# A change to a kernel

A Trainium2 kernel in Tile for eight cores. Each change is traced through the code before it is run; then its result is given, and at the end why.

## The inputs

From the reference program:

~~~python
D_MODEL = 1024
BATCH = 1
SEQ = 512
DEPTH = 2
GRID_W = 64
CTX_LEN = 256
Q_BLOCK = 128
ROPE_THETA = 10000.0
EPS = 1e-6
GQA_HEADS = 6
GQA_KV_HEADS = 2
GQA_HEAD_DIM = 64
GQA_WIDTH = GQA_HEADS * GQA_HEAD_DIM
DIFF_HEADS = 4
DIFF_QK_DIM = 32
DIFF_V_DIM = 64
DIFF_WIDTH = DIFF_HEADS * DIFF_V_DIM
MLA_HEADS = 6
MLA_NOPE = 64
MLA_ROPE = 32
MLA_V = 64
MLA_Q_RANK = 192
MLA_KV_RANK = 128
MLA_WIDTH = MLA_HEADS * MLA_V
MIX_WIDTH = GQA_WIDTH + DIFF_WIDTH + MLA_WIDTH
IN_SIZES = (
    GQA_HEADS * GQA_HEAD_DIM,
    GQA_KV_HEADS * GQA_HEAD_DIM,
    GQA_KV_HEADS * GQA_HEAD_DIM,
    2 * DIFF_HEADS * DIFF_QK_DIM,
    2 * DIFF_HEADS * DIFF_QK_DIM,
    DIFF_HEADS * DIFF_V_DIM,
    MLA_Q_RANK,
    MLA_KV_RANK,
    MLA_ROPE,
    GQA_WIDTH,
    DIFF_WIDTH,
    MLA_WIDTH,
)
IN_COLS = int(sum(IN_SIZES))
IN_SPLITS = tuple(int(s) for s in np.cumsum(IN_SIZES)[:-1])
DEEPNORM_ALPHA = (2.0 * DEPTH) ** 0.25
DEEPNORM_BETA = (8.0 * DEPTH) ** -0.25
def setup_float32(seed: int = 0) -> dict:
    key = jax.random.key(0)
    ks = jax.random.split(key, 21)
    def nrm(k, shape, s):
        return jax.random.normal(k, shape, jnp.float32) * s
    def gain(k, shape):
        return 1.0 + 0.02 * jax.random.normal(k, shape, jnp.float32)
    return {
        "x": nrm(ks[0], (BATCH, SEQ, D_MODEL), 1.0),
        "c": nrm(ks[1], (BATCH, D_MODEL), 1.0),
        "ctx": nrm(ks[2], (BATCH, CTX_LEN, D_MODEL), 1.0),
        "c_ctx": nrm(ks[3], (D_MODEL,), 1.0),
        "w_ada": nrm(ks[4], (DEPTH, D_MODEL, 3 * D_MODEL), 0.5 * D_MODEL ** -0.5),
        "b_ada": nrm(ks[5], (DEPTH, 3 * D_MODEL), 0.02),
        "w_in": nrm(ks[6], (DEPTH, D_MODEL, IN_COLS), D_MODEL ** -0.5),
        "gqa_q_g": gain(ks[7], (DEPTH, GQA_HEAD_DIM)),
        "gqa_k_g": gain(ks[8], (DEPTH, GQA_HEAD_DIM)),
        "diff_lq1": nrm(ks[9], (DEPTH, DIFF_QK_DIM), 0.1),
        "diff_lk1": nrm(ks[10], (DEPTH, DIFF_QK_DIM), 0.1),
        "diff_lq2": nrm(ks[11], (DEPTH, DIFF_QK_DIM), 0.1),
        "diff_lk2": nrm(ks[12], (DEPTH, DIFF_QK_DIM), 0.1),
        "diff_subln_g": gain(ks[13], (DEPTH, DIFF_V_DIM)),
        "mla_q_g": gain(ks[14], (DEPTH, MLA_Q_RANK)),
        "w_uq": nrm(ks[15], (DEPTH, MLA_Q_RANK, MLA_HEADS * (MLA_NOPE + MLA_ROPE)), MLA_Q_RANK ** -0.5),
        "mla_kv_g": gain(ks[16], (DEPTH, MLA_KV_RANK)),
        "w_ukv": nrm(ks[17], (DEPTH, MLA_KV_RANK, MLA_HEADS * (MLA_NOPE + MLA_V)), MLA_KV_RANK ** -0.5),
        "w_out": nrm(ks[18], (DEPTH, MIX_WIDTH, D_MODEL), DEEPNORM_BETA * MIX_WIDTH ** -0.5),
        "ln_g": gain(ks[19], (DEPTH, D_MODEL)),
        "ln_b": nrm(ks[20], (DEPTH, D_MODEL), 0.02),
    }
def setup_float32(seed=0):
    import zlib
    import numpy as np
    out = dict(_drawn_inputs(seed))
    spreads = {}
    factors = {'ctx': 6.198,
     'c_ctx': 3.474,
     'b_ada': 8.0,
     'gqa_q_g': 8.0,
     'gqa_k_g': 8.0,
     'diff_lq1': 8.0,
     'diff_lk1': 8.0,
     'diff_lq2': 8.0,
     'diff_lk2': 8.0,
     'diff_subln_g': 8.0,
     'mla_q_g': 8.0,
     'w_uq': 8.0,
     'mla_kv_g': 8.0,
     'w_ukv': 4.22}
    for name, (base, spread) in spreads.items():
        noise = np.random.default_rng([zlib.crc32(name.encode()), seed]).standard_normal(out[name].shape)
        drawn = base * np.exp(spread * noise) if base else spread * noise
        out[name] = __import__('jax').numpy.asarray(drawn.astype(out[name].dtype))
    for name, factor in factors.items():
        out[name] = (out[name] * factor).astype(out[name].dtype)
    return out
def setup_inputs():
    return {k: jnp.asarray(v).astype(jnp.bfloat16) for k, v in setup_float32(0).items()}
~~~

## The kernel

This version passes the check below. Parts that the changes do not touch are left out, as marked.

~~~python
import contextlib
import math
import numpy as np
import concourse.bass as bass
from concourse import mybir
F32 = mybir.dt.float32
BF = mybir.dt.bfloat16
FH = mybir.dt.float16
ALU = mybir.AluOpType
AF = mybir.ActivationFunctionType
AX = mybir.AxisListType
CORES = ("core_a", "core_b", "hbm")
ALPHA = 4.0 ** 0.25
EPS = 1e-6
SG, SD, SM = 64 ** -0.5, 32 ** -0.5, 96 ** -0.5
NT = 96
SRC = ((0, 64), (64, 96))
ET = mybir.EngineType
def input_shard_spec():
    return {
        "x": (None, CORES, None),
        "ctx": (None, CORES, None),
        "w_ada": (None, None, CORES),
        "b_ada": (None, CORES),
    }
def _rope_tables():
    out = np.zeros((8, NT, 256), np.float32)
    for r in range(8):
        for dim, base in ((64, 0), (32, 128)):
            half = dim // 2
            fr = (np.float32(10000.0) ** (-np.arange(0, half, 2, dtype=np.float32) / np.float32(half))).astype(np.float32)
            row = np.full((64,), r, np.float32)[:, None] * fr[None]
            col = np.arange(64, dtype=np.float32)[:, None] * fr[None]
            C = np.ones((NT, dim), np.float32)
            S = np.zeros((NT, dim), np.float32)
            C[:64] = np.concatenate([np.cos(row), np.cos(row), np.cos(col), np.cos(col)], 1)
            S[:64] = np.concatenate([-np.sin(row), np.sin(row), -np.sin(col), np.sin(col)], 1)
            out[r, :, base:base + dim] = C
            out[r, :, base + dim:base + 2 * dim] = S
        out[r, :, 192:256] = out[r, :, 128:192] * np.float32(SD)
    return out
def kernel(tc, ins, outs):
    nc = tc.nc
    V, A, G, T = nc.vector, nc.scalar, nc.gpsimd, nc.tensor
    groups = [list(range(8))]
    pid = nc.sync.partition_id()
    es = contextlib.ExitStack()
    cp = es.enter_context(tc.tile_pool(name="cp", bufs=1))
    wp = es.enter_context(tc.tile_pool(name="wp", bufs=1))
    lp = es.enter_context(tc.tile_pool(name="lp", bufs=1))
    sp = es.enter_context(tc.tile_pool(name="sp", bufs=3))
    ps = es.enter_context(tc.psum_pool(name="ps", bufs=2))
    def psA(name, dt=F32):
        return ps.tile([128, 2, 512 if dt == F32 else 1024], dt, name=name, tag="A")
    def psT(name, dt=F32):
        return ps.tile([128, 512 if dt == F32 else 1024], dt, name=name, tag="T", bufs=1)
    def psH(name, dt=F32):
        return ps.tile([128, 512 if dt == F32 else 1024], dt, name=name, tag="H", bufs=1)
    def psO(name, dt=F32):
        return ps.tile([128, 512 if dt == F32 else 1024], dt, name=name, tag="O")
    def allgather(triples, stream):
        with tc.collective(replica_groups=groups, shared_outs=[t[0] for t in triples], sems=len(triples),
                           stream=stream) as cc:
            for sem, (dst, src, pat, sizes) in zip(cc.sems, triples):
                cc.remote_dma_broadcast_einops(dst, src, remote_sem=sem, repeat=pat, **({"sizes": sizes} if sizes else {}))
            for sem, (dst, _, _, _) in zip(cc.sems, triples):
                cc.wait_inc(sem, 16, acquire=[dst])
    es.enter_context(tc.manual_schedule(engines={ET.PE, ET.DVE, ET.Activation, ET.SP}))
    A.preload_act_table_set("natural_log_exp_and_others")
    identf = cp.tile([128, 128], F32, name="identf")
    idt = nc.inline_tensor(np.eye(128, dtype=np.float32), "identc")
    c16 = cp.tile([16, 128], BF, name="c16")
    xb = cp.tile([NT, 1024], BF, name="xb")
    bada = cp.tile([128, 2, 3], BF, name="bada")
    tabs = cp.tile([NT, 256], F32, name="tabs")
    tabd = nc.inline_tensor(_rope_tables(), "ropetabs")
    C64, S64, C32, S32, C32s, S32s = (tabs[:, a:b] for a, b in
                                     ((0, 64), (64, 128), (128, 160), (160, 192), (192, 224), (224, 256)))
    SMALL = (("gqa_q_g", 64), ("gqa_k_g", 64), ("mla_q_g", 192), ("mla_kv_g", 128), ("diff_subln_g", 64),
             ("diff_lq1", 32), ("diff_lq2", 32), ("diff_lk1", 32), ("diff_lk2", 32))
    SOFF = {}
    off = 0
    for nm, n in SMALL:
        SOFF[nm] = (off, off + n)
        off += n
    srow = cp.tile([1, 2, 640], BF, name="srow")
    lnr = cp.tile([32, 128], BF, name="lnr")
    Wkv = wp.tile([128, 8, 1120], BF, name="Wkv")
    Wq = wp.tile([128, 8, 640], BF, name="Wq")
    Wg = wp.tile([128, 8, 1024], BF, name="Wg", tag="Wg")
    wuq = wp.tile([128, 2, 576], BF, name="wuq")
    wukv = wp.tile([128, 768], BF, name="wukv")
    wo = wp.tile([128, 8, 1024], BF, name="wo")
    win = [ins["w_in"][i].rearrange("(k p) c -> p k c", p=128) for i in range(2)]
    dma = nc.sync.dma_start
    def load_wada(i):
        w = wp.tile([128, 8, 384], BF, name=f"wada{i}", tag="wada")
        dma(out=w[:], in_=ins["w_ada"][i].rearrange("(k p) c -> p k c", p=128))
        return w
    def load_kv(i, k0, k1):
        dma(out=Wkv[:, k0:k1, 0:256], in_=win[i][:, k0:k1, 384:640])
        dma(out=Wkv[:, k0:k1, 256:1120], in_=win[i][:, k0:k1, 896:1760])
    def load_q(i):
        dma(out=Wq[:, :, 384:640], in_=win[i][:, :, 640:896])
        dma(out=Wq[:, :, 0:384], in_=win[i][:, :, 0:384])
    def load_g(i, a, b):
        dma(out=Wg[:, :, a:b], in_=win[i][:, :, 1760 + a:1760 + b])
    def load_ukv(i):
        dma(out=wuq[:, 0, :], in_=ins["w_uq"][i, 0:128, :])
        dma(out=wuq[0:64, 1, :], in_=ins["w_uq"][i, 128:192, :])
        dma(out=wukv[:], in_=ins["w_ukv"][i])
    def load_o(i):
        dma(out=wo[:], in_=ins["w_out"][i].rearrange("(k p) c -> p k c", p=128))
    def pace(after_ap, *tile_aps, eng=None):
        for ap in tile_aps:
            (A.copy if eng is A else (eng or G).tensor_copy)(ap, after_ap)
    dma(out=identf[:], in_=idt[:, :])
    dma(out=c16[0:8, :], in_=ins["c"][0, :].rearrange("(k p) -> k p", p=128))
    dma(out=c16[8:16, :], in_=ins["c_ctx"][:].rearrange("(k p) -> k p", p=128))
    dma(out=xb[0:64, :], in_=ins["x"][0])
    dma(out=xb[64:96, :], in_=ins["ctx"][0])
    wadas = [load_wada(0), None]
    dma(out=bada[:], in_=ins["b_ada"][:, :].rearrange("l (t p) -> p l t", p=128))
    load_kv(0, 0, 3)
    dma(out=tabs[:], in_=tabd[bass.ds(pid, 1)].rearrange("a t c -> (a t) c"))
    for j, nm in enumerate(("ln_g", "ln_b")):
        dma(out=lnr[j * 16:j * 16 + 16, :], in_=ins[nm][:, :].rearrange("l (k p) -> (l k) p", p=128))
    onesd = cp.tile([128, 128], FH, name="onesd")
    G.memset(onesd[:], 1.0 / 256)
    ones1 = cp.tile([1, NT], BF, name="ones1")
    G.memset(ones1[:], 1.0)
    onet = cp.tile([128, 1], F32, name="onet")
    G.memset(onet[:], 1.0)
    epst = cp.tile([128, 1], F32, name="epst")
    G.memset(epst[:], EPS)
    QG = cp.tile([128, 6 * NT], FH, name="QG")
    V.memset(QG[:], 0.0)
    QD = cp.tile([128, 8 * NT], FH, name="QD")
    mqTa = cp.tile([128, 2 * NT], FH, name="mqTa")
    mqTb = cp.tile([128, 2 * NT], FH, name="mqTb")
    QP = cp.tile([128, 6 * NT], FH, name="QP")
    KPE = cp.tile([128, 8, NT], FH, name="KPE")
    V.memset(mqTb[:], 0.0)
    V.memset(QP[:], 0.0)
    V.memset(KPE[96:128], 0.0)
    V.memset(wuq[64:128, 1, :], 0.0)
    V.memset(QD[:], 0.0)
    for nm, n in SMALL:
        a, b = SOFF[nm]
        nc.gpsimd.dma_start(out=srow[:, :, a:b], in_=ins[nm][:, :].rearrange("l n -> (l n)").rearrange("(o l n) -> o l n", o=1, l=2))
    identb = cp.tile([128, 128], BF, name="identb")
    V.tensor_copy(identb[:], identf[:])
    identh = cp.tile([128, 128], FH, name="identh")
    V.tensor_copy(identh[:], identf[:])
    wrm = cp.tile([128, 512], BF, name="wrm")
    V.memset(wrm[:], 0.0)
    def warm(n, bank=None):
        pw = (bank or psO)("pw")
        pw = pw[:, 0, :] if bank is psA else pw
        for _ in range(n):
            T.matmul(pw[:, 0:512], wrm[:, 0:128], wrm[:], start=True, stop=True)
    def split(src, hi, lo, eng=None):
        A.copy(hi, src)
        (eng or V).tensor_tensor(lo, src, hi, ALU.subtract)
    def rsqrt_act(out, in_, scale, p):
        A.activation(out, in_, AF.Ln, scale=scale, bias=epst[0:p, :])
        A.activation(out, out, AF.Exp, scale=-0.5)
    def sigmoid_act(out, in_, p):
        A.activation(out, in_, AF.Exp, scale=-1.0)
        A.activation(out, out, AF.Ln, bias=onet[0:p, :])
        A.activation(out, out, AF.Exp, scale=-1.0)
    pc = psT("pc", BF)
    T.transpose(pc[:, 0:16], c16[:], identb[0:16, 0:16])
    cf = cp.tile([128, 16], F32, name="cf")
    sigmoid_act(cf[:], pc[:, 0:16], 128)
    V.tensor_tensor(cf[:], cf[:], pc[:, 0:16], ALU.mult)
    csp = cp.tile([128, 2, 16], FH, name="csp")
    split(cf[:], csp[:, 0, :], csp[:, 1, :])
    cview = csp[:].rearrange("p h (s k) -> p k h s", s=2)
    mmine = [cp.tile([128, 3, 2], F32, name=f"mmine{i}") for i in range(2)]
    hold0 = {}
    def mod_mm(i):
        hold0[i] = pm = psH(f"pm{i}")
        for t in range(3):
            o = pm[:, t * 4:t * 4 + 4]
            for k in range(8):
                T.matmul(o, wadas[i][:, k, t * 128:(t + 1) * 128], cview[:, k], start=(k == 0), stop=(k == 7))
    def mod_ev(i):
        pmv = hold0[i][:, 0:12].rearrange("p (t h s) -> p t h s", h=2, s=2)
        msum = cp.tile([128, 3, 2], F32, name=f"msum{i}")
        V.tensor_tensor(msum[:], pmv[:, :, 0, :], bada[:, i, :].unsqueeze(2).to_broadcast([128, 3, 2]), ALU.add)
        V.tensor_tensor(mmine[i][:], pmv[:, :, 1, :], msum[:], ALU.add)
    def mod_gather(i):
        mall = cp.tile([128, 8, 6], F32, name=f"mall{i}")
        allgather([(mall[:], mmine[i][:].rearrange("p t s -> p (t s)"), "R p f -> S p R f", None)], f"m{i}")
        return mall
    def mod_views(i, mall):
        mall1 = cp.tile([128, 8, 6], F32, name=f"mallp{i}")
        V.tensor_scalar(mall1[:], mall[:], 1.0, None, ALU.add)
        v0, v1 = (t[:].rearrange("p r (t s) -> p s (r t)", s=2) for t in (mall, mall1))
        return (lambda a, b, s: v0[:, s, a:b], lambda a, b, s: v1[:, s, 8 + a:8 + b], lambda a, b, s: v0[:, s, 16 + a:16 + b])
    U = cp.tile([128, 8, NT], F32, name="U")
    Uh = cp.tile([128, 8, 2, NT], FH, name="Uh")
    def ln_mm(pst, k, n):
        T.matmul(pst[:, 0:2 * n], onesd[:], Uh[:, k, :, 0:n], start=(k == 0), stop=(k == 7))
    def ln_finish(pst, n):
        mu = sp.tile([128, NT], F32, name="mu", bufs=2)
        A.mul(mu[:, 0:n], pst[:, 0:n], 0.25)
        mu2 = sp.tile([128, NT], F32, name="mu2", bufs=2)
        V.tensor_tensor(mu2[:, 0:n], mu[:, 0:n], mu[:, 0:n], ALU.mult)
        va = sp.tile([128, NT], F32, name="va", bufs=2)
        V.scalar_tensor_tensor(va[:, 0:n], pst[:, n:2 * n], 4.0, mu2[:, 0:n], ALU.mult, ALU.subtract)
        V.tensor_scalar(va[:, 0:n], va[:, 0:n], 0.0, None, ALU.max)
        rs = sp.tile([128, NT], F32, name="rs", bufs=2)
        rsqrt_act(rs[:, 0:n], va[:, 0:n], 1.0, 128)
        return mu[:, 0:n], rs[:, 0:n]
    st = cp.tile([NT, 2, 6], F32, name="lnst")
    for c in range(2):
        V.bn_stats(st[:, c, :], xb[:, c * 512:(c + 1) * 512])
    mv = cp.tile([NT, 2], F32, name="lnmv")
    V.bn_aggr(mv[:], st[:].rearrange("p a b -> p (a b)"))
    rs0 = cp.tile([NT, 1], F32, name="rs0")
    rsqrt_act(rs0[:], mv[:, 1:2], 1.0, NT)
    xh = lp.tile([NT, 1024], F32, name="xh", tag="U2")
# ... lines 225 to 231 left out
    mod_ev(0)
    malls = [mod_gather(0), None]
    nrm = cp.tile([128, 8, NT], F32, name="nrm")
    pace(malls[0][0:1, 0, 0:1], Wkv[0:1, 3, 0:1])
# ... lines 236 to 240 left out
    def tables_mm(li, pcs):
        T.matmul(pcs[0:NT, 0:512], ones1[:], srow[:, li, 0:512], start=True, stop=True)
        return pcs
    def tables_mm2(li, pcl):
        T.matmul(pcl[0:NT, 0:128], ones1[:], srow[:, li, 512:640], start=True, stop=True)
        return pcl
    def make_tables(li, pcs):
        lam_init = 0.8 - 0.6 * math.exp(-0.3 * li)
        for nm, n in (("gCq", 64), ("gSq", 64), ("gCk", 64), ("gSk", 64), ("mqg", 192), ("kvg", 128), ("sub_g", 64)):
            tb[nm] = lp.tile([NT, n], F32, name=nm)
# ... lines 251 to 259 left out
    def make_tablesA(li, pcs):
        lam_init = 0.8 - 0.6 * math.exp(-0.3 * li)
        a, b = SOFF["mla_kv_g"]
        A.copy(tb["kvg"][:], pcs[0:NT, a:b])
        a, b = SOFF["mla_q_g"]
        A.mul(tb["mqg"][:], pcs[0:NT, a:b], SM)
        a, b = SOFF["diff_subln_g"]
        A.mul(tb["sub_g"][:], pcs[0:NT, a:b], 1.0 - lam_init)
    def make_tables2(li, pcl):
        lam_init = 0.8 - 0.6 * math.exp(-0.3 * li)
        tb["nlam"] = lp.tile([NT, 1], F32, name="nlam")
        lkv = sp.tile([NT, 64], F32, name="lkv", bufs=1)
        V.tensor_copy(lkv[:], pcl[0:NT, 64:128])
        lpr = sp.tile([NT, 2, 32], F32, name="lpr", bufs=1)
        V.tensor_tensor(lpr[:].rearrange("p a n -> p (a n)"), pcl[0:NT, 0:64], lkv[:], ALU.mult)
        ls = sp.tile([NT, 2], F32, name="ls")
        V.tensor_reduce(ls[:], lpr[:], AX.X, ALU.add)
        le = sp.tile([NT, 2], F32, name="le")
        A.activation(le[:], ls[:], AF.Exp)
        V.tensor_tensor(tb["nlam"][:], le[:, 1:2], le[:, 0:1], ALU.subtract)
        V.tensor_scalar(tb["nlam"][:], tb["nlam"][:], -lam_init, None, ALU.add)
    mods = [mod_views(0, malls[0]), None]
    hh_ = cp.tile([128, 8, NT], FH, name="hhi")
    hl_ = cp.tile([128, 8, NT], FH, name="hlo")
    hf = cp.tile([128, 8, NT], F32, name="hf")
    def make_h(md, src, c0, c1, ctx_eng):
        sh, sc, _ = md
        n = c1 - c0
        for s, (ta, tb_) in enumerate(SRC):
            e = ctx_eng if s else V
            w_ = tb_ - ta
            o = hf[:, c0:c1, ta:tb_]
            e.tensor_tensor(o, src[:, :, ta:tb_], sc(c0, c1, s).unsqueeze(2).to_broadcast([128, n, w_]), ALU.mult)
            e.tensor_tensor(o, o, sh(c0, c1, s).unsqueeze(2).to_broadcast([128, n, w_]), ALU.add)
        A.copy(hh_[:, c0:c1, :], hf[:, c0:c1, :])
        G.tensor_tensor(hl_[:, c0:c1, :], hf[:, c0:c1, :], hh_[:, c0:c1, :], ALU.subtract)
    lnT = cp.tile([128, 32], F32, name="lnT")
    ax = cp.tile([128, 8, NT], F32, name="ax")
    def rope(dst, z, Ct, St, H, D, n):
        q = D // 4
        t1 = sp.tile([NT, 384], F32, name="rt1", bufs=2)
        t2 = sp.tile([NT, 384], F32, name="rt2", bufs=2)
        v1 = t1[0:n, 0:H * D].rearrange("p (h d) -> p h d", d=D)
        V.tensor_tensor(v1, z.rearrange("p (h d) -> p h d", d=D), Ct[0:n].unsqueeze(1).to_broadcast([n, H, D]), ALU.mult)
        t2v = t2[0:n, 0:H * D].rearrange("p (h f a q) -> p a h f q", h=H, f=2, a=2)
        zv = z.rearrange("p (h f a q) -> p a h f q", h=H, f=2, a=2)
        Sv = St[0:n].rearrange("p (f a q) -> p a f q", f=2, a=2)
        for ab in range(2):
            V.tensor_tensor(t2v[:, ab], zv[:, 1 - ab], Sv[:, ab].unsqueeze(1).to_broadcast([n, H, 2, q]), ALU.mult)
        V.tensor_tensor(dst, t1[0:n, 0:H * D], t2[0:n, 0:H * D], ALU.add)
    def ssq(z, H, D, acc, n):
        junk = sp.tile([NT, 192], F32, name="junk", bufs=2)
        for h in range(H):
            A.activation(junk[0:n, 0:D], z[:, h * D:(h + 1) * D], AF.Square, accum_out=acc[:, h:h + 1])
    uqn = cp.tile([128, 2, 384], BF, name="uqn")
    wuk = cp.tile([128, 384], BF, name="wuk")
    hold = {}
    def weight_prep():
        G.tensor_copy(uqn[:].rearrange("p c (h d) -> p c h d", d=64),
                      wuq[:].rearrange("p c (h d) -> p c h d", d=96)[:, :, :, 0:64])
        pwk = psH("pwk", BF)
        for b in range(2):
            for j in range(3):
                T.transpose(pwk[b * 64:b * 64 + 64, j * 128:(j + 1) * 128],
                            wukv[:].rearrange("p (h d) -> p h d", d=128)[:, 2 * j + b, 0:64], identb[:])
        hold["pwk"] = pwk
    def weight_ev():
        A.copy(wuk[:], hold["pwk"][:, 0:384])
    for li in range(2):
# ... lines 329 to 345 left out
        def kv_mm(zt, c0, c1, k, stop):
            T.matmul(zt[:, 0:c1 - c0], hh_[:, k, :], Wkv[:, k, c0:c1], start=(k == 0), stop=stop)
# ... lines 348 to 360 left out
        mineA = lp.tile([NT, 384], FH, name="mineA")
        mineB = lp.tile([NT, nv], FH, name=f"mineB{li}", tag="mineB")
        KS = lp.tile([NT, 5, 128], FH, name="KS")
        KP = lp.tile([NT, 96], FH, name="KP")
        gk = lp.tile([NT, 128], F32, name="gk")
        kvn = lp.tile([NT, 128], F32, name="kvn")
        kpe = lp.tile([NT, 32], F32, name="kpe")
        mqn = lp.tile([NT, 192], F32, name="mqn")
        mqs = lp.tile([NT, 2, 192], FH, name="mqs")
        kss = sp.tile([NT, 4], F32, name="kss")
        krs = sp.tile([NT, 4], F32, name="krs")
        mKA = lp.tile([128, 5 * NT], FH, name="mKA")
        mKP = lp.tile([96, NT], FH, name="mKP")
        KA = lp.tile([128, 8, 3 * NT], FH, name="KA")
        KM = lp.tile([128, 8, 2 * NT], FH, name="KM")
        Vt = lp.tile([128, 6, 384], FH, name="Vt")
        Vm = lp.tile([128, 6, nv], FH, name=f"Vm{li}", tag="Vm")
        QS3 = lp.tile([NT, 256], FH, name="QS3")
        zqs = lp.tile([NT, 384], F32, name="zqs")
# ... lines 380 to 392 left out
        A.copy(mKA[:, 0:3 * NT], ptA[:, 0:3 * NT])
        allgather([(KA[:], mKA[:, 0:3 * NT], "R p f -> S p R f", None),
                   (Vt[:], mineA[:], "R (k t) c -> S (R t) k c", {"k": 6})], f"ka{li}")
        zq = psH("pzq")[0:nq, :]
# ... lines 397 to 428 left out
        def q0_pe():
            hold["pt4"] = pt4 = psT("pt4", FH)
            for j in range(2):
                T.transpose(pt4[:, j * nq:(j + 1) * nq], mqs[0:nq, j, 0:128], identh[0:nq, 0:nq])
            for j in range(2):
                T.transpose(pt4[0:64, (2 + j) * nq:(3 + j) * nq], mqs[0:nq, j, 128:192], identh[0:nq, 0:nq])
        def q0_ev():
            pt4 = hold["pt4"]
            V.tensor_copy(mqTa[:, 0:2 * nq], pt4[:, 0:2 * nq])
            V.tensor_copy(mqTb[0:64, 0:2 * nq], pt4[0:64, 2 * nq:4 * nq])
        def kb_pe():
            hold["ptB"] = ptB = psT("ptB", FH)
            for s in range(2):
                T.transpose(ptB[:, s * NT:(s + 1) * NT], KS[:, 3 + s, :], identh[0:NT, 0:NT])
            T.transpose(ptB[0:96, 2 * NT:3 * NT], KP[:], identh[0:NT, 0:NT])
        def kb_A():
            ptB = hold["ptB"]
            A.copy(mKA[:, 3 * NT:5 * NT], ptB[:, 0:2 * NT])
            A.copy(mKP[:], ptB[0:96, 2 * NT:3 * NT])
            allgather([(KM[:], mKA[:, 3 * NT:5 * NT], "R p f -> S p R f", None),
                       (KPE[0:96], mKP[:], "R p f -> S p R f", None),
                       (Vm[:], mineB[:], "R (k t) c -> S (R t) k c", {"k": 6})], f"km{li}")
        KAv = KA[:].rearrange("p r (s t) -> p r s t", t=NT)
        KMv = KM[:].rearrange("p r (s t) -> p r s t", t=NT)
        gq = lp.tile([NT, 384], F32, name="gq")
        gqt = lp.tile([NT, 384], F32, name="gqt")
        gqs = lp.tile([NT, 384], F32, name="gqs")
        qrs = sp.tile([NT, 6], F32, name="qrs")
        def gqa_pre():
            n = nq
            z = zqs[0:n]
            G.tensor_tensor(gqs[0:n], z, z, ALU.mult)
            g3 = gq[0:n].rearrange("p (h d) -> p h d", d=64)
            G.tensor_tensor(g3, z.rearrange("p (h d) -> p h d", d=64), tb["gCq"][0:n].unsqueeze(1).to_broadcast([n, 6, 64]), ALU.mult)
            t2v = gqt[0:n].rearrange("p (h f a q) -> p a h f q", h=6, f=2, a=2)
            zv = z.rearrange("p (h f a q) -> p a h f q", h=6, f=2, a=2)
            Sv = tb["gSq"][0:n].rearrange("p (f a q) -> p a f q", f=2, a=2)
            for ab in range(2):
                G.tensor_tensor(t2v[:, ab], zv[:, 1 - ab], Sv[:, ab].unsqueeze(1).to_broadcast([n, 6, 2, 16]), ALU.mult)
            G.tensor_tensor(gq[0:n], gq[0:n], gqt[0:n], ALU.add)
        def gqa_pre2():
            qss = sp.tile([NT, 6], F32, name="qss")
            V.tensor_reduce(qss[0:nq], gqs[0:nq].rearrange("p (h d) -> p h d", d=64), AX.X, ALU.add)
            hold["qss"] = qss
        def gqa_rs_A():
            rsqrt_act(qrs[0:nq], hold["qss"][0:nq], 1.0 / 64, nq)
        QS1 = lp.tile([NT, 3, 2, 64], FH, name="QS1")
        def gqa_a():
            G.tensor_tensor(QS1[0:nq].rearrange("p j a d -> p a j d"), gq[0:nq].rearrange("p (a j d) -> p a j d", a=2, d=64),
                            qrs[0:nq].rearrange("p (a j) -> p a j", a=2).unsqueeze(3).to_broadcast([nq, 2, 3, 64]), ALU.mult)
        def gqa_b_pe():
            hold["pt1"] = pt1 = psH("pt1", FH)
            for j in range(3):
                T.transpose(pt1[:, j * nq:(j + 1) * nq], QS1[0:nq, j].rearrange("p a d -> p (a d)"), identh[0:nq, 0:nq])
        def gqa_b_V():
            p1v = hold["pt1"][:, 0:3 * nq].rearrange("p (j t) -> p j t", t=nq)
            for a in range(2):
                r = slice(64 * a, 64 * a + 64)
                V.tensor_copy(QG[r, a * 192:a * 192 + 192].rearrange("p (j t) -> p j t", t=64), p1v[r, :, 0:64])
                if L1:
                    V.tensor_copy(
                        QG[r, 384 + a * 96:384 + a * 96 + 96].rearrange("p (j t) -> p j t", t=32), p1v[r, :, 64:96])
        QS4 = lp.tile([NT, 6, 96], FH, name="QS4")
        qnh = lp.tile([128, 3 * NT], FH, name="qnh")
        qnl = lp.tile([128, 3 * NT], FH, name="qnl")
        QAh = lp.tile([128, 6 * NT], FH, name="QAh")
        QAl = lp.tile([128, 6 * NT], FH, name="QAl")
        def mla_a_pe():
            uqv = wuq[:].rearrange("p c (h d) -> p c h d", d=96)
            hold["ppe"] = ppe = psO("ppe")
            hold["pnt"] = pnt = psO("pnt")
            for j in range(3):
                for n_, (c, l) in enumerate(mq_t):
                    T.matmul(pnt[:, j * nq:(j + 1) * nq], uqn[:, c, j * 128:(j + 1) * 128], l, start=(n_ == 0), stop=(n_ == 3))
            for n_, (c, l) in enumerate(mq_t):
                T.matmul(ppe[0:nq, 0:192], l, uqv[:, c, :, 64:96], start=(n_ == 0), stop=(n_ == 3))
        def mla_a_A():
            A.copy(qnh[:, 0:3 * nq], hold["pnt"][:, 0:3 * nq])
        def mla_a_V():
            V.tensor_tensor(qnl[:, 0:3 * nq], hold["pnt"][:, 0:3 * nq], qnh[:, 0:3 * nq], ALU.subtract)
        def mla_b_pe():
            hold["pq"] = pq = [psH("pqa0"), psO("pqa1")]
            for b in range(2):
                for j in range(3):
                    for n_, q in enumerate((qnh, qnl)):
                        T.matmul(pq[b][:, j * nq:(j + 1) * nq], wuk[b * 64:b * 64 + 64, j * 128:(j + 1) * 128],
                                 q[b * 64:b * 64 + 64, j * nq:(j + 1) * nq], start=(n_ == 0), stop=(n_ == 1))
        def mla_b_parts(a):
            v = hold["pq"][a][:, 0:3 * nq].rearrange("p (h t) -> p h t", t=nq)
            yield v[:, :, 0:64], *(q[:, a * 192:a * 192 + 192].rearrange("p (j t) -> p j t", t=64) for q in (QAh, QAl))
            if L1:
                yield v[:, :, 64:96], *(q[:, 384 + a * 96:384 + a * 96 + 96].rearrange("p (j t) -> p j t", t=32) for q in (QAh, QAl))
        def mla_b_A(a):
            for src, hi, lo in mla_b_parts(a):
                A.copy(hi, src)
        def mla_b_V(a):
            for src, hi, lo in mla_b_parts(a):
                V.tensor_tensor(lo, src, hi, ALU.subtract)
        def mla_c_ev():
            qpe = lp.tile([NT, 192], F32, name="qpe")
            rope(qpe[0:nq], hold["ppe"][0:nq, 0:192], C32, S32, 6, 32, nq)
            q3 = qpe[0:nq].rearrange("p (h d) -> p h d", d=32)
            V.tensor_copy(QS4[0:nq, :, 0:32], q3)
            G.tensor_tensor(QS4[0:nq, :, 64:96], q3, QS4[0:nq, :, 0:32], ALU.subtract)
            G.tensor_copy(QS4[0:nq, :, 32:64], QS4[0:nq, :, 0:32])
        def mla_d_pe():
            hold["pt5"] = pt5 = psH("pt5", FH)
            for h in range(6):
                p = h // 2 + 3 * (h % 2)
                T.transpose(pt5[0:96, p * nq:(p + 1) * nq], QS4[0:nq, h, :], identh[0:nq, 0:nq])
        def mla_d_A():
            p5v = hold["pt5"][0:96, 0:6 * nq].rearrange("p (h t) -> p h t", t=nq)
            A.copy(QP[0:96, 0:384].rearrange("p (h t) -> p h t", t=64), p5v[:, :, 0:64])
            if L1:
                A.copy(QP[0:96, 384:576].rearrange("p (h t) -> p h t", t=32), p5v[:, :, 64:96])
        GT = lp.tile([128, 2, 3 * NT], F32, name="GT")
        GB = lp.tile([NT, 256], F32, name="GB")
        def gate_T(j, *jjs):
            if 0 in jjs:
                hold[f"pg{j}"] = psH(f"pg{j}")
            pg = hold[f"pg{j}"]
            for jj in jjs:
                c0 = jj * 128 + (640 if j else 0)
                o = pg[:, jj * nq:(jj + 1) * nq]
                hs = (hh_, hl_) if (L1 and j) else (hh_,)
                for k in range(8):
                    for n_, h in enumerate(hs):
                        T.matmul(o, Wg[:, k, c0:c0 + 128], h[:, k, 0:nq], start=(k == 0 and n_ == 0),
                                 stop=(k == 7 and n_ == len(hs) - 1))
        def gate_T_A(j):
            pg = hold[f"pg{j}"]
            hold["gte", j] = gte = sp.tile([128, 3 * NT], F32, name="gte", bufs=2)
            sigmoid_act(gte[:, 0:3 * nq], pg[:, 0:3 * nq], 128)
        def gate_T_V(j):
            pg, gte = hold[f"pg{j}"], hold["gte", j]
            V.tensor_tensor(GT[:, j, 0:3 * nq], gte[:, 0:3 * nq], pg[:, 0:3 * nq], ALU.mult)
        def gate_B():
            pgb = psO("pgb")
            for k in range(8):
                T.matmul(pgb[0:nq, 0:256], hh_[:, k, 0:nq], Wg[:, k, 384:640], start=(k == 0), stop=(k == 7))
            hold["pgb"] = pgb
        def gate_B_A():
            hold["gbe"] = gbe = lp.tile([NT, 256], F32, name="gbe")
            sigmoid_act(gbe[0:nq], hold["pgb"][0:nq, 0:256], nq)
        def gate_B_V():
            pgb, gbe = hold["pgb"], hold["gbe"]
            V.tensor_tensor(GB[0:nq], gbe[0:nq], pgb[0:nq, 0:256], ALU.mult)
            GB3 = GB[0:nq].rearrange("p (h d) -> p h d", d=64)
            G.tensor_tensor(GB3, GB3, tb["sub_g"][0:nq].unsqueeze(1).to_broadcast([nq, 4, 64]), ALU.mult)
        def residual_prep():
            if L1:
                ptx = psH("ptx", BF)
                for k in range(8):
                    T.transpose(ptx[:, k * NT:(k + 1) * NT], xb[:, k * 128:(k + 1) * 128], identb[0:NT, 0:NT])
                hold["ptx"] = ptx
        def residual_ev():
            if L1:
                A.mul(ax[:], hold["ptx"][:, 0:8 * NT].rearrange("p (k t) -> p k t", t=NT), ALPHA)
        def lnT_pe():
            hold["pln"] = pln = psH("pln", BF)
            T.transpose(pln[:, 0:32], lnr[:], identb[0:32, 0:32])
        def lnT_ev():
            A.copy(lnT[:], hold["pln"][:, 0:32])
        def next_mods():
            if L1:
                malls[1] = mod_gather(1)
        hhT = lp.tile([128, 8, NT], FH, name="hhT")
        hlT = lp.tile([128, 3, NT], FH, name="hlT")
        def keyord(kv, k0, k1):
            return kv.rearrange("p r (k t) -> p k r t", t=16)[:, k0:k1]
        def stage1(t):
            n, ctx = t["n"], t["ctx"]
            S = psA("S")
# ... lines 602 to 613 left out
        def stage1m(t):
            n, Sv, nk, ax = t["n"], t["S"], t["nk"], t["ax"]
            mx = sp.tile([128, 1], F32, name="mx", bufs=4)
            V.tensor_reduce(mx[0:n], Sv, ax, ALU.max, negate=True)
            t["mx"] = mx
        def stage1e(t):
            n, Sv, nk, mx = t["n"], t["S"], t["nk"], t["mx"]
            P = sp.tile([128, 768], FH, name="P", bufs=3)
            l = sp.tile([128, 1], F32, name="l", bufs=4)
            Pd = P[0:n, 0:nk]
            if nk == 768:
                Pd = Pd.rearrange("p (a k) -> p a k", a=2)
            A.activation(Pd, Sv, AF.Exp, bias=mx[0:n], accum_out=l[0:n])
            t["P"], t["l"] = P, l
        def stage1b(t):
# ... lines 629 to 637 left out
            rl = sp.tile([128, 1], F32, name="rl", bufs=4)
            V.reciprocal(rl[0:n], l[0:n])
            Pn = sp.tile([128, 768], FH, name="Pn", bufs=3)
            V.tensor_scalar(Pn[0:n, 0:nk], P[0:n, 0:nk], rl[0:n], None, ALU.mult)
            t["Pn"] = Pn[0:n, 0:nk].rearrange("p (k f) -> p k f", f=128)
        def stage2(t):
            n, nb, Pn = t["n"], t["nb"], t["Pn"]
            pt = psT("ppt", FH)
            for kt in range(nb):
                T.transpose(pt[:, kt * n:(kt + 1) * n], Pn[:, kt], identh[0:n, 0:n])
            t["pt"] = pt
        def stage2e(t):
            n, nb, pt = t["n"], t["nb"], t["pt"]
            PT = sp.tile([128, 768], FH, name="PT", bufs=3)
            (V.tensor_copy if t["dve"] else A.copy)(PT[:, 0:nb * n], pt[:, 0:nb * n])
            t["PT"] = PT[:, 0:nb * n].rearrange("p (k q) -> p k q", q=n)
        def stage3(t):
            t["pv"](t["PT"], 4 if t["ctx"] else 0)
            if t.get("post"):
                t["post"]()
        def qcols(h0, nh, ctx):
            return (slice(None), slice(384 + h0 * 32, 384 + (h0 + nh) * 32) if ctx else slice(h0 * 64, (h0 + nh) * 64))
        acc = {}
        def og_bank():
            if "og" not in acc:
                acc["og"] = psO("og")
                acc["olc"] = acc["og"][:, 288:480]
            return acc["og"]
# ... lines 666 to 668 left out
            def pv(PT, k0):
                og_bank()
                ogv = acc["og"][:, 0:3 * nq].rearrange("p (c t) -> p c t", t=nq)
                for a in range(nh):
                    h = h0 + a
                    b, g = (h % 2) * 64, h // 3
                    o = ogv[b:b + 64, h // 2, t0:t0 + w]
                    for kt in range(k0, 6):
                        T.matmul(o, Vt[:, kt, g * 64:g * 64 + 64], PT[:, kt - k0, a * w:(a + 1) * w],
                                 start=(kt == k0), stop=(kt == 5))
            return dict(n=nh * w, ctx=ctx, passes=[(QG[qcols(h0, nh, ctx)], KAv[:, :, 0, :])], pv=pv)
        def gqa_post():
            og = acc["og"]
            V.tensor_tensor(hhT[:, 0:3, 0:nq], og[:, 0:3 * nq].rearrange("p (c t) -> p c t", t=nq),
                            GT[:, 0, 0:3 * nq].rearrange("p (c t) -> p c t", t=nq), ALU.mult)
        RL = lp.tile([NT, 2, 4], F32, name="RL")
        def diff_tile(j, ctx):
            w = 32 if ctx else 64
            t0 = 64 if ctx else 0
            if ctx:
                lhs, slot, hs = QD[:, 512 + j * 128:640 + j * 128], 1 + j, range(4 * j, 4 * j + 4)
            else:
                lhs, slot, hs = QD[:, j * 128:(j + 1) * 128], 1 + j // 2, range(2 * j, 2 * j + 2)
            def pv(PT, k0):
                if "od" not in acc:
                    acc["od"] = psO("od")
                for a, hh in enumerate(hs):
                    hd, s = hh // 2, hh % 2
                    o = acc["od"][t0:t0 + w, s * 256 + hd * 64:s * 256 + hd * 64 + 64]
                    for kt in range(k0, 6):
                        T.matmul(o, PT[:, kt - k0, a * w:(a + 1) * w], Vt[:, kt, 128 + hd * 64:192 + hd * 64],
                                 start=(kt == k0), stop=(kt == 5))
            return dict(n=128, ctx=ctx, passes=[(lhs, KAv[:, :, slot, :])], pv=pv,
                        rl=[RL[t0:t0 + w, hh % 2, hh // 2:hh // 2 + 1] for hh in hs])
        def diff_post():
            od = acc["od"]
            V.tensor_scalar(RL[0:nq, 1, :], RL[0:nq, 1, :], tb["nlam"][0:nq], None, ALU.mult)
            dd = lp.tile([NT, 2, 256], F32, name="dd")
            V.tensor_tensor(dd[0:nq].rearrange("p s (h d) -> p s h d", d=64), od[0:nq, 0:512].rearrange("p (s h d) -> p s h d", s=2, d=64),
                            RL[0:nq].unsqueeze(3).to_broadcast([nq, 2, 4, 64]), ALU.mult)
            do = lp.tile([NT, 256], F32, name="do")
            G.tensor_tensor(do[0:nq], dd[0:nq, 0, :], dd[0:nq, 1, :], ALU.add)
            dq2 = lp.tile([NT, 256], F32, name="dq2")
            G.tensor_tensor(dq2[0:nq], do[0:nq], do[0:nq], ALU.mult)
            acc["do"], acc["dq2"] = do, dq2
        def diff_norm():
            dss = sp.tile([NT, 4], F32, name="dss")
            V.tensor_reduce(dss[0:nq], acc["dq2"][0:nq].rearrange("p (h d) -> p h d", d=64), AX.X, ALU.add)
            acc["dss"] = dss
            do = acc["do"]
            G.tensor_tensor(do[0:nq], do[0:nq], GB[0:nq], ALU.mult)
        def diff_rs_A():
            acc["drs"] = drs = sp.tile([NT, 4], F32, name="drs")
            rsqrt_act(drs[0:nq], acc["dss"][0:nq], 1.0 / 64, nq)
        def diff_gate():
            do, drs = acc["do"], acc["drs"]
            dsp = lp.tile([NT, 256], FH, name="dsp")
            G.tensor_tensor(dsp[0:nq].rearrange("p (h d) -> p h d", d=64), do[0:nq].rearrange("p (h d) -> p h d", d=64),
                            drs[0:nq].unsqueeze(2).to_broadcast([nq, 4, 64]), ALU.mult)
            acc["dsp"] = dsp
        def diff_fin():
            pt6 = psH("pt6", FH)
            for c in range(2):
                T.transpose(pt6[:, c * nq:(c + 1) * nq], acc["dsp"][0:nq, c * 128:(c + 1) * 128], identh[0:nq, 0:nq])
            hold["pt6"] = pt6
        def diff_fin_A():
            pt6 = hold["pt6"]
            A.copy(hhT[:, 3:5, 0:nq], pt6[:, 0:2 * nq].rearrange("p (c t) -> p c t", t=nq))
        OLh = lp.tile([128, 6, NT], FH, name="OLh")
        OLl = lp.tile([128, 6, NT], FH, name="OLl")
# ... lines 739 to 743 left out
            def pv(PT, k0):
                key = "olc" if ctx else "oll"
                if ctx:
                    og_bank()
                elif key not in acc:
                    acc[key] = psO(key)
                o = acc[key][:, h0 * w:(h0 + nh) * w]
                for kt in range(k0, 6):
                    for hl in range(nhl):
                        T.matmul(o, Vm[:, kt, hl * 128:128 + hl * 128], PT[:, kt - k0, :],
                                 start=(kt == k0 and hl == 0), stop=(kt == 5 and hl == nhl - 1))
            return dict(n=nh * w, ctx=ctx, pv=pv,
                        passes=[(QAh[c], KMv[:, :, 0, :]), (QAh[c], KMv[:, :, 1, :]), (QAl[c], KMv[:, :, 0, :]),
                                (QP[c], KPE[:])])
        def mla_o(ctx):
            w = 32 if ctx else 64
            t0 = 64 if ctx else 0
            v = acc["olc" if ctx else "oll"][:, 0:6 * w].rearrange("p (h t) -> p h t", t=w)
            return v, OLh[:, :, t0:t0 + w], OLl[:, :, t0:t0 + w]
        def mla_o_A(ctx):
            v, hi, lo = mla_o(ctx)
            A.copy(hi, v)
        def mla_o_V(ctx):
            v, hi, lo = mla_o(ctx)
            V.tensor_tensor(lo, v, hi, ALU.subtract)
        def mla_fin():
            hold["om"] = om = psH("om")
            qs = (OLh, OLl)[0:nhl]
            for h in (0, 2, 4, 1, 3, 5):
                b = (h % 2) * 64
                o = om[b:b + 64, (h // 2) * nq:(h // 2 + 1) * nq]
                for n_, q in enumerate(qs):
                    T.matmul(o, ukvv[:, h, 64:128], q[:, h // 2 + 3 * (h % 2), 0:nq], start=(n_ == 0), stop=(n_ == nhl - 1))
        def mla_fin_ev():
            omv = hold["om"][:, 0:3 * nq].rearrange("p (c t) -> p c t", t=nq)
            gv = GT[:, 1, 0:3 * nq].rearrange("p (c t) -> p c t", t=nq)
            if L1:
                hold["tm"] = tm = lp.tile([128, 3, NT], F32, name="tm")
                V.tensor_tensor(tm[:], omv, gv, ALU.mult)
            else:
                V.tensor_tensor(hhT[:, 5:8, 0:nq], omv, gv, ALU.mult)
        def mla_fin_A():
            A.copy(hhT[:, 5:8, :], hold["tm"][:])
        def mla_fin_V():
            V.tensor_tensor(hlT[:], hold["tm"][:], hhT[:, 5:8, :], ALU.subtract)
        dl = [diff_tile(j, False) for j in range(4)]
        ml = [mla_tile(h0, 2, False) for h0 in (0, 2, 4)]
        gl = [gqa_tile(h0, 2, False) for h0 in (0, 2, 4)]
        dc = [diff_tile(j, True) for j in range(2)] if L1 else []
        mc = [mla_tile(0, 4, True), mla_tile(4, 2, True)] if L1 else []
        gc_ = [gqa_tile(0, 4, True), gqa_tile(4, 2, True)] if L1 else []
        if L1:
            tiles = dl[0:3] + dc[0:1] + dl[3:4] + dc[1:2] + ml[0:1] + gl[0:1] + ml[1:2] + mc[0:1] + ml[2:3]
            tiles += mc[1:2] + gc_[0:1] + gl[1:2] + gc_[1:2] + gl[2:3]
        else:
            tiles = dl + ml + gl
        (dl + dc)[-1]["post"] = diff_post
        gl[-1]["post"] = gqa_post
        def on(f, *a):
            return lambda: f(*a)
        def more_loads():
            pace(QP[0:1, 0:1], Wg[0:1, 0, 0:1], eng=V)
            load_g(0, 0, 384)
            wadas[1] = load_wada(1)
            load_o(0)
            load_kv(1, 0, 8)
            load_q(1)
        def out_mm(ks, lows, first, last):
            terms = [(k, hhT[:, k, 0:nq]) for k in ks] + [(k, hlT[:, k - 5, :]) for k in lows]
            for c in range(8):
                if first and c % 4 == 0:
                    T.matmul(acc["py"][:, c // 4, 0:4 * nq], wrm[:, 0:128], wrm[:, 0:4 * nq], start=True, stop=False)
                for n_, (k, h) in enumerate(terms):
                    T.matmul(acc["py"][:, c // 4, (c % 4) * nq:(c % 4 + 1) * nq], wo[:, k, c * 128:(c + 1) * 128], h,
                             start=False, stop=(last and c % 4 == 3 and n_ == len(terms) - 1))
        def pre_out():
            acc["py"] = psA("py")
            out_mm((3, 4), (), True, False)
        mids, pes, evAs, evVs, evBs = {}, {}, {}, {}, {}
        if L1:
            mids.update({0: [q0_pe]})
            pes.update({0: [weight_prep, mla_a_pe, gqa_pre], 1: [mla_b_pe, kb_pe], 2: [residual_prep], 3: [mla_d_pe], 4: [gate_B, lnT_pe],
                        5: [gqa_b_pe], 6: [on(gate_T, 1, 0)], 7: [on(gate_T, 1, 1)], 8: [on(gate_T, 1, 2)], 10: [on(mod_mm, 1)],
                        12: [diff_fin], 13: [on(gate_T, 0, 0, 1)], 14: [on(gate_T, 0, 2)], 15: [pre_out], 16: [mla_fin]})
            evAs.update({1: [mla_a_A, weight_ev], 2: [on(mla_b_A, 0), on(mla_b_A, 1), kb_A], 4: [mla_d_A, gqa_rs_A], 11: [diff_rs_A],
                         14: [on(mla_o_A, False)], 15: [on(mla_o_A, True)], 18: [mla_fin_A]})
            evBs.update({3: [residual_ev], 5: [lnT_ev, gate_B_A], 9: [on(gate_T_A, 1)], 13: [diff_fin_A], 15: [on(gate_T_A, 0)]})
            evVs.update({0: [q0_ev], 1: [mla_a_V, mla_c_ev], 2: [on(mla_b_V, 0)], 3: [on(mla_b_V, 1), gqa_pre2],
                         4: [gqa_a, more_loads], 6: [gqa_b_V, gate_B_V], 10: [on(gate_T_V, 1), diff_norm],
                         11: [on(mod_ev, 1), next_mods, diff_gate], 14: [on(mla_o_V, False)],
                         15: [on(mla_o_V, True)], 16: [on(gate_T_V, 0), on(load_g, 1, 0, 1024)], 17: [mla_fin_ev], 18: [mla_fin_V]})
        else:
            mids.update({0: [q0_pe]})
            pes.update({0: [weight_prep, mla_a_pe, gqa_pre, kb_pe], 1: [mla_b_pe], 2: [mla_d_pe], 3: [gqa_b_pe, gate_B],
                        5: [on(gate_T, 1, 0, 1, 2)], 7: [on(gate_T, 0, 0, 1, 2)], 9: [diff_fin], 10: [mla_fin, pre_out]})
            evAs.update({1: [mla_a_A, weight_ev, kb_A], 2: [on(mla_b_A, 0), on(mla_b_A, 1)], 3: [mla_d_A, gqa_rs_A], 8: [diff_rs_A],
                         10: [on(mla_o_A, False)]})
            evBs.update({4: [gate_B_A], 6: [on(gate_T_A, 1)], 8: [on(gate_T_A, 0)], 10: [diff_fin_A]})
            evVs.update({0: [q0_ev], 1: [mla_a_V, mla_c_ev], 2: [on(mla_b_V, 0), on(mla_b_V, 1), gqa_pre2], 3: [gqa_a],
                         4: [gqa_b_V], 5: [gate_B_V], 7: [diff_norm, on(gate_T_V, 1)], 8: [diff_gate], 9: [on(gate_T_V, 0)], 11: [mla_fin_ev]})
        for i, t in enumerate(tiles):
            t["dve"] = i % 2 == 1
        nt_ = len(tiles)
        def run(d, i):
            for f in d.get(i, []):
                f()
        run(mids, -1)
        for i in range(nt_ + 3):
            if i < nt_:
                stage1(tiles[i])
                stage1m(tiles[i])
            run(mids, i)
            if 0 <= i - 2 < nt_:
                stage2(tiles[i - 2])
                stage2e(tiles[i - 2])
            run(pes, i - 1)
            run(evAs, i)
            if 0 <= i - 1 < nt_:
                stage1b(tiles[i - 1])
            run(evVs, i)
            if i < nt_:
                stage1e(tiles[i])
            run(evBs, i)
            if 0 <= i - 3 < nt_:
                stage3(tiles[i - 3])
        gts = md[2]
        lng = lambda k: lnT[:, li * 8 + k:li * 8 + k + 1]
        lnb = lambda k: lnT[:, li * 8 + 16 + k:li * 8 + 17 + k]
        pst = psT("pst")
        out_mm((5, 6, 7), (5, 6, 7) if L1 else (), False, False)
        out_mm((0, 1, 2), (), False, True)
        for b in range(2):
            c4 = slice(4 * b, 4 * b + 4)
            pyb = acc["py"][:, b, 0:4 * nq].rearrange("p (c t) -> p c t", t=nq)
            for s, (ta, tb_) in enumerate(SRC[0:2 if L1 else 1]):
                V.tensor_tensor(U[:, c4, ta:tb_], pyb[:, :, ta:tb_], gts(4 * b, 4 * b + 4, s).unsqueeze(2).to_broadcast([128, 4, tb_ - ta]), ALU.mult)
            for c in (4 * b, 4 * b + 2):
                c2 = slice(c, c + 2)
                V.tensor_tensor(U[:, c2, 0:nq], U[:, c2, 0:nq], ax[:, c2, 0:nq], ALU.add)
                A.activation(Uh[:, c2, 1, 0:nq], U[:, c2, 0:nq], AF.Square, scale=0.25)
                for k in (c, c + 1):
                    (G.tensor_copy if k % 2 else A.copy)(Uh[:, k, 0, 0:nq], U[:, k, 0:nq])
                for k in (c, c + 1):
                    ln_mm(pst, k, nq)
        if L1:
            load_ukv(1)
            load_o(1)
            mods[1] = mod_views(1, malls[1])
        mu, rs = ln_finish(pst, nq)
        if L1:
            pct2 = psA("pct")
            pct, pct2 = tables_mm(1, pct2[:, 0, :]), tables_mm2(1, pct2[:, 1, :])
        def bc(ap, n):
            return ap.unsqueeze(1).to_broadcast([128, n, nq])
        if L1:
            pst2 = psH("pst2")
            x1 = lp.tile([128, 8, NT], F32, name="x1", tag="U2")
            for c in (0, 4):
                n4 = nrm[:, c:c + 4, :]
                V.tensor_tensor(n4, U[:, c:c + 4, :], bc(mu, 4), ALU.subtract)
                V.tensor_tensor(n4, n4, bc(rs, 4), ALU.mult)
            for k in range(4):
                A.activation(x1[:, k, :], nrm[:, k, :], AF.Identity, scale=lng(k), bias=lnb(k))
            gb_, bb_ = (lnT[:, li * 8 + o + 4:li * 8 + o + 8].unsqueeze(2).to_broadcast([128, 4, NT]) for o in (0, 16))
            V.tensor_tensor(nrm[:, 4:8, :], nrm[:, 4:8, :], gb_, ALU.mult)
            V.tensor_tensor(x1[:, 4:8, :], nrm[:, 4:8, :], bb_, ALU.add)
            for c in (0, 2):
                G.tensor_copy(Uh[:, c:c + 2, 0, :], x1[:, c:c + 2, :])
                A.activation(Uh[:, c:c + 2, 1, :], x1[:, c:c + 2, :], AF.Square, scale=0.25)
            V.scalar_tensor_tensor(Uh[:, 4:8, 1, :], x1[:, 4:8, :], 0.0625, x1[:, 4:8, :], ALU.mult, ALU.mult)
            for c in (4, 6):
                A.copy(Uh[:, c:c + 2, 0, :], x1[:, c:c + 2, :])
            for k in range(8):
                ln_mm(pst2, k, NT)
            warm(8)
            mu, rs = ln_finish(pst2, NT)
            for a, b in ((0, 2), (2, 5), (5, 8)):
                n2 = nrm[:, a:b, :]
                V.tensor_tensor(n2, x1[:, a:b, :], bc(mu, b - a), ALU.subtract)
                V.tensor_tensor(n2, n2, bc(rs, b - a), ALU.mult)
                make_h(mods[1], n2, a, b, G)
            G.tensor_scalar(ax[:, :, 0:64], x1[:, :, 0:64], ALPHA, None, ALU.mult)
        else:
            xo = lp.tile([128, 8, 64], BF, name="xo")
            pto = psT("pto", BF)
            ob = lp.tile([64, 1024], BF, name="ob")
            oall = wp.tile([64, 8, 1024], BF, name="oall", tag="Wg")
            for c in (0, 4):
                n3 = nrm[:, c:c + 4, 0:64]
                V.tensor_tensor(n3, U[:, c:c + 4, 0:64], bc(mu, 4), ALU.subtract)
                V.tensor_tensor(n3, n3, bc(rs, 4), ALU.mult)
                if c == 0:
                    for k in range(4):
                        A.activation(xo[:, k, :], nrm[:, k, 0:64], AF.Identity, scale=lng(k), bias=lnb(k))
                else:
                    gb_, bb_ = (lnT[:, li * 8 + o + c:li * 8 + o + c + 4].unsqueeze(2).to_broadcast([128, 4, 64]) for o in (0, 16))
                    V.tensor_tensor(n3, n3, gb_, ALU.mult)
                    V.tensor_tensor(xo[:, c:c + 4, :], n3, bb_, ALU.add)
                for k in range(c, c + 4):
                    T.transpose(pto[0:64, k * 128:(k + 1) * 128], xo[:, k, :], identb[:])
                hs = slice(c * 128, c * 128 + 512)
                (V.tensor_copy if c else A.copy)(ob[:, hs], pto[0:64, hs])
            halves = [slice(0, 512), slice(512, 1024)]
            allgather([(oall[:, :, hs], ob[:, hs], "R p f -> S p R f", None) for hs in halves], "o")
            for hs in halves:
                nc.sync.dma_start(out=outs[0][0].rearrange("(r p) f -> p r f", p=64)[:, :, hs], in_=oall[:, :, hs])
    es.close()
~~~

## The check

Each version is built for the chip and then run in the instruction-level simulator with its race detector on. The run must end, and the outputs must be finite and agree with the reference within bounds. A version can fail by a data race, a semaphore race, a deadlock, NaN or inf, wrong values, a read of memory that it has not written, or a refusal by the build. The simulator fills memory that was never written with NaN and refuses most reads of bytes that still belong to an earlier tile. Tile gives a tile its slot at its first write; tiles of one tag take their slots in the order in which the code first writes them, while other ready work may be reordered; a deadlock over slots is found when the kernel is built. The race detector takes semaphore waits and drains, with what follows from them, as order. Queue order serves between TensorE's matmuls and transposes, except in the row-tile case below; on another engine it does not order a compute instruction's write after an earlier compute instruction's read, whatever the distance. It also counts as data races, when nothing orders them, two engines on one PSUM bank and 32-partition quadrant, reads included; two matmuls from different row tiles of one tiling mode into one bank and quadrant; and two Pool instructions in which different Q7 cores both read or both write the same 16 partitions, the cores being counted from each operand's start partition. A wait on an engine's compute instruction covers its earlier compute instructions. Most reads of SBUF or PSUM bytes last written under another tensor's name are refused, padding included.

## Change 1, to the kernel above

~~~diff
--- before.py
+++ after.py
@@ -3,6 +3,8 @@
 import numpy as np
 import concourse.bass as bass
 from concourse import mybir
+from concourse.libnrt import PhysicalAddress
+from concourse.replica_groups import get_dma_mask_from_physical, logical_to_physical_core_id
 F32 = mybir.dt.float32
 BF = mybir.dt.bfloat16
 FH = mybir.dt.float16
@@ -944,7 +946,21 @@
                 hs = slice(c * 128, c * 128 + 512)
                 (V.tensor_copy if c else A.copy)(ob[:, hs], pto[0:64, hs])
             halves = [slice(0, 512), slice(512, 1024)]
-            allgather([(oall[:, :, hs], ob[:, hs], "R p f -> S p R f", None) for hs in halves], "o")
-            for hs in halves:
-                nc.sync.dma_start(out=outs[0][0].rearrange("(r p) f -> p r f", p=64)[:, :, hs], in_=oall[:, :, hs])
+            with tc.collective(replica_groups=groups, shared_outs=[oall[:]], sems=2, stream="o") as cc:
+                for arm in tc.SwitchCoreId([ET.Pool, ET.SP], n=512):
+                    rank = arm.logical % 8
+                    phys = [logical_to_physical_core_id(arm.logical - rank + r, arm.node_id_4) for r in range(8)]
+                    if rank:
+                        dst = PhysicalAddress.from_phys(phys[0])
+                        for sem, hs in zip(cc.sems, halves):
+                            cc.remote_dma(oall[:, rank, hs], ob[:, hs], remote_sem=sem, pid=dst.pnc, routing_id=dst.rid,
+                                          dma_engine_mask=get_dma_mask_from_physical(phys[rank], phys[0]))
+                    else:
+                        cc.wait_entry_barrier(synchronizes=[oall[:]])
+                        inc = sum(bin(get_dma_mask_from_physical(phys[r], phys[0])).count("1") for r in range(1, 8))
+                        for sem, hs in zip(cc.sems, halves):
+                            cc.wait_inc(sem, inc, acquire=[oall[:, :, hs]])
+                        nc.sync.dma_start(out=outs[0][0, 0:64, :], in_=ob[:])
+                        for hs in halves:
+                            nc.sync.dma_start(out=outs[0][0, 64:512, :].rearrange("(r p) f -> p r f", p=64)[:, :, hs], in_=oall[:, 1:8, hs])
     es.close()
~~~

### Trace

1. The diff, hunk by hunk.
 - Imports: `PhysicalAddress`, `get_dma_mask_from_physical` and `logical_to_physical_core_id` are added; no memory is touched.
 - Tail of the second layer: `allgather(..., "o")` and the two full output DMAs go. In their place stands one collective on stream "o" with two semaphores and `shared_outs=[oall[:]]`. Inside it, a switch over core ids runs on Pool and SP.
 - Senders touch `ob` and rank 0's `oall`. Rank 0 touches `oall`, `ob` and `outs[0]`. Tags, PSUM banks and tile shapes are unchanged.

2. Removed block and its waits. The old helper sent both halves from each core to all eight, then ran `cc.wait_inc(sem, 16, acquire=[dst])` per half, and every core wrote all 512 rows. Now ranks 1 to 7 send to one target, and only rank 0 waits and writes. The waits removed from ranks 1 to 7 guarded reads of their own `oall`. Those reads are removed too, so no reader is left without its wait.

3. Indices at the sender. `ob` is [64, 1024]; `halves` are columns 0:512 and 512:1024. Rank 1 sends `ob[:, 0:512]` to `oall[:, 1, 0:512]`, a [64, 512] BF slab on both sides, then the second half on the second semaphore. Rank 4 uses slot 4, rank 7 slot 7, the last of `oall`'s eight. No two senders share bytes. `phys[0]` is formed from `arm.logical - rank`, the first core of the group of eight. For logical 0 to 7 that is 0; for 8 to 15 it is 8. With 512 arms every group start is a multiple of eight, so the index stays in range.

4. Who writes `ob` before it is sent? The first half comes from `A.copy(ob[:, hs], pto[0:64, hs])`, the second from `V.tensor_copy`. `hs` at that point is 0:512 for c = 0 and 512:1024 for c = 4, so both halves are complete. The reads in `cc.remote_dma(oall[:, rank, hs], ob[:, hs], ...)` and `in_=ob[:]` are ordinary tile reads, and the dependency tracking puts waits on Activation and VectorE before them. `ob` is not written again, so a late read meets no later write. Closed.

5. Can a sender write into rank 0 while Wg is still being read there? `oall` is `tag="Wg"` in `wp` with `bufs=1`: 8 × 1024 × 2 = 16384 bytes per partition, the same slot as `Wg`. Wg's last readers are the second layer's `gate_T` and `gate_B` matmuls. `shared_outs=[oall[:]]` declares the whole of `oall` as written by peers, as the old helper declared its two halves, so the collective's ready signal from rank 0 falls after the slot's release. On the sender, `remote_dma` belongs to that collective. Rank 0 issues no send, and `cc.wait_entry_barrier(synchronizes=[oall[:]])` supplies its side of the barrier explicitly. The printed lines do not show the internal wait of `remote_dma`. No printed line breaks that handshake.

6. Do the semaphore counts agree? The old broadcast waited for 16 with eight sources, which is 2 increments per source on a semaphore. The new wait is `inc = sum(bin(mask).count("1") for r in range(1, 8))`, one per engine in each sender's mask. The sender passes the same expression, `get_dma_mask_from_physical(phys[rank], phys[0])`, with source and target in the same order. If each mask has 2 engines, inc = 14; other mask sizes are summed sender by sender. The Trainium skill's DMA page says that each participating engine's last descriptor posts a strongly ordered +1, so a sum of mask bits counts all landings of seven transfers. It also warns that an ordinary DMA's semaphore should be awaited at multiples of 16. That concerns the full set of engines posting or being filled up; this transfer is restricted by a mask and counted at the receiver.

7. Can an increment for half two satisfy the wait for half one? `zip(cc.sems, halves)` pairs sem 0 with 0:512 and sem 1 with 512:1024 on both sides. Several senders share one semaphore, and the DMA page warns against early fills, but the wait takes the full total of all seven. A partial total from six senders is short by the seventh's mask, so no earlier value passes.

8. Reads at rank 0. `oall[:, 1:8, hs]` is [64, 7, 512]. The target `outs[0][0, 64:512, :]` has 448 rows; `(r p) f` with p = 64 gives r = 7, so the shapes match and slot r carries rows 64r to 64r + 63. Slot 0 of `oall` is never written, though `acquire` names `oall[:, :, hs]`; acquire is an ordering declaration and the DMA begins at slot 1. Rows 0 to 63 come from `ob` directly. The 64-row and 448-row writes are disjoint, and the two halves are disjoint in columns. No DRAM overlap follows.

9. Can the switch stall? Rank 0 waits for the barrier and then for seven senders. Each sender needs only the ready signals and its own `ob`. Rank 0's ready signal depends on Wg's release, which rests on earlier PE work, and never on data from this collective. No cycle appears. Engines match: SP issues the output DMAs, and both engines used are in `[ET.Pool, ET.SP]`. PE, DVE and Activation have no instructions in any arm.

10. Operand legality. All transfers are BF to BF, with SBUF partitions 0 to 63 in dim 0. `oall[:, 1:8, hs]` steps later dims inside a partition's row: slot stride 1024 elements, inner run 512. `ob` starts at partition 0. No PSUM operand and no cast is involved.

11. Outputs on ranks 1 to 7. Only rank 0's arm names `outs[0]`, so the other seven cores leave their copies unwritten. Does the check read those copies? The statement speaks of outputs agreeing with the reference and the kernel declares no output sharding; the printed text does not settle which core's copy is compared. The values that rank 0 returns are the complete 512 rows. This remains the one open risk, and no failing line on rank 0's side supports it.

12. Weighing. Slots, shapes, counts and waits fit, and the left-out lines do not touch the tail. The riskiest new access is the remote write into `oall` over Wg's old bytes, closed by `shared_outs=[oall[:]]` with the entry barrier; the read after it is closed by `cc.wait_inc(sem, inc, ...)`. The remaining doubt is the unwritten output on seven cores, which would show as NaN if compared. The forecast is that the version passes.

Verdict before the run: it passes the check (chance of passing: 66 in 100).

### Result

The version passed the check.

## Why change 1 passed

A near version read memory that it had not written, or went out of bounds:

~~~text
concourse.bass_interp.WorkerFailure: Worker process crashed during simulation: 2 (exit code 1), 3 (exit code 1), 6 (exit code 1), 7 (exit code 1)
Worker 2 raised RuntimeError: Attempt to read data for sbuf tensor oall_2315 (id: 352) accessed memory that's potentially conflicting with
- Wg_123 (line 92, id: 15)
(The other workers' errors are in this exception's `raised`, and on stderr.)
~~~

From that version to this one:

~~~diff
--- before.py
+++ after.py
@@ -948,5 +948,5 @@
             halves = [slice(0, 512), slice(512, 1024)]
             with tc.collective(replica_groups=groups, shared_outs=[oall[:]], sems=2, stream="o") as cc:
-                for arm in tc.SwitchCoreId([ET.Pool], n=512):
+                for arm in tc.SwitchCoreId([ET.Pool, ET.SP], n=512):
                     rank = arm.logical % 8
                     phys = [logical_to_physical_core_id(arm.logical - rank + r, arm.node_id_4) for r in range(8)]
@@ -961,6 +961,6 @@
                         for sem, hs in zip(cc.sems, halves):
                             cc.wait_inc(sem, inc, acquire=[oall[:, :, hs]])
-            nc.sync.dma_start(out=outs[0][0, 0:64, :], in_=ob[:])
-            for hs in halves:
-                nc.sync.dma_start(out=outs[0][0, 64:512, :].rearrange("(r p) f -> p r f", p=64)[:, :, hs], in_=oall[:, 1:8, hs])
+                        nc.sync.dma_start(out=outs[0][0, 0:64, :], in_=ob[:])
+                        for hs in halves:
+                            nc.sync.dma_start(out=outs[0][0, 64:512, :].rearrange("(r p) f -> p r f", p=64)[:, :, hs], in_=oall[:, 1:8, hs])
     es.close()
~~~

The likeliest break is a read of `oall` on a core that nobody sends to. Only rank 0 is a target: `dst = PhysicalAddress.from_phys(phys[0])`. On ranks 1 to 7 `oall` is a declared tile in the slot of `Wg`, and its bytes are still Wg's.

The near version placed the three output DMAs after the switch, so every core ran `in_=oall[:, 1:8, hs]`. A read after the join waits for the largest total over the arms, and the join pads the other arms up to it. The count therefore did not hold those reads back, and no data stood behind it. The message names the pair: `oall_2315` against `Wg_123`, on worker 2. The numbering of workers against ranks is not printed.

Here the same DMAs stand in the `else` arm, and the switch names `[ET.Pool, ET.SP]`, since `nc.sync` issues them. Only rank 0 reads, only slots 1 to 7, which seven senders fill. `cc.wait_inc(sem, inc, acquire=[oall[:, :, hs]])` makes each read wait for its half's full count, summed from the masks the senders pass. Slot 0 is never read; rows 0 to 63 come from `ob`.

The deciding rule, that most reads of SBUF or PSUM bytes last written under another tensor's name are refused, comes from the stated check and the message.

On a chip. No chip run of this version is shown, and a pass in the simulator leaves that open.

The trace in hindsight. The forecast was right. Step 2 decided it: the waits removed from ranks 1 to 7 guarded reads of their own `oall`, and "Those reads are removed too". Step 12 ranks the remote write as riskiest and misses that this arm placement is what the near version broke.

Step 9 is false in "Rank 0 waits for the barrier and then for seven senders": `cc.wait_inc` by default holds no engine. Of the three output DMAs, only the later `oall` reads wait for that count; the DMA from `ob` does not.

Step 11's doubt is settled for the check: output unwritten on seven cores does not fail it. Step 5 partly rested on an unprinted handshake inside `remote_dma`.

To carry over. When an all-to-all gather becomes a send to one core, check that every read of the receive buffer runs only where its bytes were last written under its own name: here only on that core and only over the slots its senders fill, and not after the join of the switch, where every core ran it.
